# Two transformer blocks: gated conv mixer, then stick-breaking and gated linear attention

A Trainium2 kernel in raw Bass, and a series of changes to it. Each change is traced through the code, then its result is given.

The kernel runs each engine as its own instruction stream and orders the streams only by counting semaphores. Weights arrive by DMA in units of 256 columns and are split into high and low parts by the scalar and vector engines; the tensor engine accumulates tiles into the four banks `ps`, and `bank_read[k]` counts their evacuation. In the second block the tensor, scalar and vector engines walk one list, `MIXER`, which interleaves weight tiles, attention steps and the events that share the bank `aux[2]`, most of them for the gated linear attention. For that bank `aux2_filled` and `aux2_read` each rise once per event, so a fill waits until the previous contents have been read. An `o` event puts a head's output into `tA`, and the `ms` event multiplies it by an inverse root held in `tb(n % 2)` and by a Silu gate held in `yb`.

## The inputs

The reference program's inputs, by name, type and shape:

~~~text
x: float32 [1, 512, 1024]
norm_mix_g: float32 [1, 1024]
w_in: float32 [1, 1024, 7168]
b_gate: float32 [1, 2048]
norm_v_g: float32 [1, 1024]
w_s: float32 [1, 8, 128, 128]
b_s: float32 [1, 8, 128]
conv_w: float32 [1, 3, 1024]
w_proj_a: float32 [1, 1024, 1024]
w_proj_b: float32 [1, 1024, 1024]
w_out: float32 [1, 1024, 1024]
norm_ff_g: float32 [1, 1024]
w_ff1: float32 [1, 1024, 4096]
w_ff2: float32 [1, 4096, 1024]
norm_final_g: float32 [1024]
c_2: float32 [1, 1024]
w_ada_2: float32 [1, 1024, 6144]
b_ada_2: float32 [1, 6144]
g_norm1_2: float32 [1, 1024]
w_in_2: float32 [1, 1024, 3088]
w_fg2_2: float32 [1, 16, 256]
b_fg2_2: float32 [1, 256]
g_gla_out_2: float32 [1, 512]
w_out_2: float32 [1, 1024, 1024]
g_norm2_2: float32 [1, 1024]
w_up_2: float32 [1, 1024, 5632]
w_conv_2: float32 [1, 3, 5632]
b_conv_2: float32 [1, 5632]
w_down_2: float32 [1, 2816, 1024]
g_final_2: float32 [1024]
~~~

## The kernel

This version passes the check below. Parts that the changes do not touch are left out, as marked.

~~~python
from contextlib import ExitStack
import concourse.bass as bass
from concourse import mybir
P = 128
S = 512
D = 1024
KT = D // P
UNIT = 256
NBLK = S // P
EPS = 1e-6
F2 = 2816
SB_HEADS, SB_DIM = 8, 64
GLA_HEADS, DK, DV, CHUNK = 4, 64, 128, 64
NCH = S // CHUNK
RANK = 16
TAU = 16.0
NMOD = 6
F32 = mybir.dt.float32
F32R = mybir.dt.float32r
BF16 = mybir.dt.bfloat16
ALU = mybir.AluOpType
ACT = mybir.ActivationFunctionType
QUADS = [("v", 2), ("u", 2), ("ga", 2), ("pa", 2), ("cg", 2), ("xs", 2), ("bg", 2), ("gb", 2), ("pb", 2),
         ("out", 2), ("ff", 16), ("w2", 6), ("out2", 2), ("mlp", 12), ("last_up", 3), ("last_down", 2)]
FIRST = {}
for _name, _n in QUADS:
    FIRST[_name] = sum(n for _, n in QUADS[:len(FIRST)])
NQ = sum(n for _, n in QUADS)
OPERANDS = [("n1", 8), ("u", 8), ("bg", 8), ("pb", 8), ("n2", 8), ("ff", 32), ("n3", 8), ("gla", 4),
            ("n4", 8), ("mlp", 16), ("last", 6)]
MADE = {}
for _name, _n in OPERANDS:
    MADE[_name] = sum(n for _, n in OPERANDS[:len(MADE)])
VALUES = [(name, n) for name, n in OPERANDS if name != "bg"] + [("final", 8)]
VALUED = {}
for _name, _n in VALUES:
    VALUED[_name] = sum(n for _, n in VALUES[:len(VALUED)])
C_NMIX, C_BGATE, C_NV, C_CONV, C_NFF, C_C, C_NFIN = 0, 8, 24, 32, 56, 64, 72
C_BADA, C_G1, C_BFG, C_GGLA, C_G2, C_GFIN = 128, 176, 184, 186, 190, 198
C_WCONV, C_BCONV = 256, 388
F2T = 2 * F2 // P
ADA = 3 * P
N_ITEMS = 4 * SB_HEADS
Z_BOUND = 40.0
# ... lines 45 to 51 left out
    def attend(n=1):
        nonlocal step
        for _ in range(n):
            if step < N_ITEMS:
                order.append(("z", step))
            if 1 <= step <= N_ITEMS:
                order.append(("tri", step - 1))
            if 2 <= step <= N_ITEMS + 1:
                order.append(("pv", step - 2))
            step += 1
# ... lines 62 to 76 left out
MIXER = mixer_schedule()
AUX2 = {e: n for n, e in enumerate(e for e in MIXER if e[0] in ("turn_v", "fg", "turn_k", "turn_gv", "kv", "o", "ms"))}
def item(m):
    h, i = m // 4, 3 - m % 4
    return h, i, P * i, S - P * i
def build(nc, a, out):
    ctx = ExitStack()
    with ctx:
        def sb(name, cols, dt=F32, parts=P):
            return ctx.enter_context(nc.sbuf_tensor(name, [parts, cols], dt))
        def sem(name):
            return ctx.enter_context(nc.semaphore(name))
        scratch = ExitStack()
        under_hi0 = scratch.enter_context(nc.sbuf_tensor("under_hi0", [P, KT * S], F32))
        under_lo0 = scratch.enter_context(nc.sbuf_tensor("under_lo0", [P, KT * S], F32))
# ... lines 92 to 96 left out
        OP = [(hi0, lo0), (hi1, lo1)]
# ... lines 98 to 110 left out
        spread = sb("inverse_rms_diagonals", S)
        rms = sb("rms_by_token", 2 * NBLK)
        tA = [sb(f"value{j}", S) for j in range(2)]
        tB = sb("evacuated", 2 * S)
        yb = sb("conv_or_gate", 4 * S)
        shared = sb("ada_or_attention", 6 * S)
        acc = sb("ada_sums", ADA)
        stat = sb("v_stats", 3 * NBLK)
        decay = sb("decay", 2 * NCH)
        raw_gf = sb("raw_gf", KT * RANK)
        ident = sb("identity", P)
        ones = sb("ones", P)
        columns3 = sb("mean_columns", 3)
        mean_h = sb("mean_of_head", P)
        neg_one = sb("minus_ones", P)
        neg_tri = sb("minus_lower_triangle", P)
        before = sb("key_before_query", P)
        epsc = sb("eps", 1)
        ps = [ctx.enter_context(nc.psum_tensor(f"bank{k}", [P, S], F32)) for k in range(4)]
        aux = [ctx.enter_context(nc.psum_tensor(f"aux{k}", [P, S], F32)) for k in range(4)]
        gq = [mixw[:, p * S:(p + 1) * S] for p in range(2)]
        gk = [mixb[:, p * S:(p + 1) * S] for p in range(2)]
        gate_y = [under_hi0[:, (4 + p) * S:(5 + p) * S] for p in range(2)]
        gate_e = [under_hi0[:, (6 + p) * S:(7 + p) * S] for p in range(2)]
        states = under_hi0[:, 4 * S:8 * S]
        k_tok = under_lo0[:, 4 * S:6 * S]
        gf_t = under_lo0[0:RANK, 6 * S:7 * S]
        wfg = yb[0:RANK, 0:2 * P]
        E = [shared[:, j * S:(j + 1) * S] for j in range(3)]
        SP = [shared[:, (3 + j) * S:(4 + j) * S] for j in range(2)]
        later = shared[:, 5 * S:6 * S]
        ada_raw = shared[:, 0:KT * ADA]
        v_tok = kept[:, 0:4 * S]
        gv_tok = kept[:, 4 * S:8 * S]
        vec_rows = kept[:, 0:512]
        ws_rows = kept[:, 1024:2048]
        ssum3 = yb[:, 2 * S:3 * S]
        one = ones[:, 0:1]
        sq3 = [yb[:, S:2 * S], yb[:, 3 * S:4 * S]]
        mean_w, eps_mean, eps_sq = (columns3[:, n:n + 1] for n in range(3))
        def tb(j):
            return tB[:, j * S:(j + 1) * S]
        X_BANKS = [aux[3], ps[3], ps[2], ps[1]]
        def tile(buf, n):
            return buf[:, bass.ds(n * S, S)]
        def col(c, n=1):
            return table[:, bass.ds(c, n)]
        vec_loaded, ws_loaded, small_loaded = (sem(n) for n in ("vec_loaded", "ws_loaded", "small_loaded"))
        x_loaded = [sem(f"x_loaded{c}") for c in range(4)]
        consts, masks_begun = sem("consts"), sem("masks_begun")
        rows_turned, table_kept, ws_turned, ws_kept, x_turned, x_kept = (
            sem(n) for n in ("rows_turned", "table_kept", "ws_turned", "ws_kept", "x_turned", "x_kept"))
        c_ready = sem("c_ready")
        raw_landed = [sem(f"raw_landed{j}") for j in range(2)]
        w_hi_done, w_lo_done, tile_done = sem("w_hi_done"), sem("w_lo_done"), sem("tile_done")
        bank_read = [sem(f"bank_read{k}") for k in range(4)]
        value, act_hi, operand = sem("value"), sem("act_hi"), sem("operand")
        sq_done, sum_added, sq3_done, sum3_added, norm_summed, rms_done, inv_done, diag_done, norm_spread = (
            sem(n) for n in ("sq_done", "sum_added", "sq3_done", "sum3_added", "norm_summed", "rms_done", "inv_done",
                             "diag_done", "norm_spread"))
        v_turned, v_kept, v_sumsq, v_rms, v_inv, v_normed = (
            sem(n) for n in ("v_turned", "v_kept", "v_sumsq", "v_rms", "v_inv", "v_normed"))
        mixed, mix_biased, tap0, tap1, tap2 = (sem(n) for n in ("mixed", "mix_biased", "tap0", "tap1", "tap2"))
        ada_landed, ada_step, ada_turned, mod_done = (sem(n) for n in ("ada_landed", "ada_step", "ada_turned", "mod_done"))
        silu_done = sem("silu_done")
        aux2_filled, aux2_read = sem("aux2_filled"), sem("aux2_read")
        gf_zeroed, gf_hi, gf_lo = sem("gf_zeroed"), sem("gf_hi"), sem("gf_lo")
        g_abs, g_exp, g_log, g_sp, g_cum, g_rest, g_dec, k_dec, g_state, o_sq, g_inv, g_scaled = (
            sem(n) for n in ("g_abs", "g_exp", "g_log", "g_sp", "g_cum", "g_rest", "g_dec", "k_dec", "g_state",
                             "o_sq", "g_inv", "g_scaled"))
        reset_ready, gate_done = sem("reset_ready"), sem("gate_done")
        z_done, z_low, z_exp, z_log, sp_raw, sp_done, tri_done, w_exp, w_masked, pv_done, later_done = (
            sem(n) for n in ("z_done", "z_low", "z_exp", "z_log", "sp_raw", "sp_done", "tri_done", "w_exp",
                             "w_masked", "pv_done", "later_done"))
        attn_hi, attn_lo = sem("attn_hi"), sem("attn_lo")
        out_turned, out_kept, out_written = sem("out_turned"), sem("out_kept"), sem("out_written")
        block = ctx.enter_context(nc.Block())
        F = FIRST
        MIX_Q = F["w2"]
        LAST_K = (F2 - 2 * D) // P
        mixer_columns = [2 * S, 2 * S + UNIT, 0, UNIT, S, S + UNIT, 3 * S, 3 * S + UNIT,
                         4 * S, 4 * S + UNIT, 5 * S, 5 * S + UNIT]
        NORM = {name: n for n, name in enumerate(["n1", "n2", "n3", "between", "n4", "final"])}
        SUM = {name: n for n, name in enumerate(["n1", "n2", "between", "n4", "final"])}
        def rows(w):
            return w.rearrange("(k p) n -> p k n", p=P)
        @block.sync
        def _(sp):
            xt = a["x"][0].rearrange("(b p) n -> p b n", p=P)
# ... lines 200 to 203 left out
            def unit(q, j, w, row_tile, column, k_tiles=KT):
                if not (isinstance(q, int) and q == 0):
                    sp.wait_ge(w_lo_done, 4 * (q - 1) + 2 * j + 2)
                sp.dma_start(raw[j][:, 0:k_tiles * UNIT].rearrange("p (k n) -> p k n", n=UNIT),
                             rows(w)[:, bass.ds(row_tile, k_tiles), bass.ds(column, UNIT)])\
                  .then_inc(raw_landed[j], 16)
            def columns(q0, w, c0, n=2):
                with sp.Fori(0, n) as i:
                    for j in range(2):
                        unit(q0 + i, j, w, 0, c0 + 2 * UNIT * i + UNIT * j)
# ... lines 214 to 266 left out
        def _(pool):
# ... lines 268 to 282 left out
            pool.memset(neg_one[:, :], -1.0).then_inc(consts, 1)
            pool.memset(epsc[:, :], EPS).then_inc(consts, 1)
            pool.dma_start(ws_rows.rearrange("p (g j) -> p g j", g=8),
                           a["w_s"][0].rearrange("g i j -> i g j")).then_inc(ws_loaded, 16)
# ... lines 287 to 296 left out
        def _(pe):
# ... lines 298 to 314 left out
            def made(base):
                return lambda kt: pe.wait_ge(operand, base + kt + 1)
            def quads(name, op, base, n=2):
                with pe.Fori(0, n) as i:
                    for k in range(4):
                        stream_tile(F[name] + i, k, op, made(base) if k == 0 else None)
            def turn(dst, src, signal):
                for b in range(NBLK):
                    mm = pe.transpose(dst[:, b * P:(b + 1) * P], src[:, b * P:(b + 1) * P], ident[:, :])
                mm.then_inc(signal, 1)
# ... lines 325 to 336 left out
            def spread_rms(norm, bank=1):
                pe.wait_ge(diag_done, NORM[norm] + 1)
                pe.matmul(aux[bank][:, :], ones[:, :], spread[:, :], start=True, stop=True).then_inc(norm_spread, 1)
# ... lines 340 to 363 left out
            def v_turn(n):
                pe.wait_ge(bank_read[n % 4], n // 4 + 1)
                if n >= 2:
                    pe.wait_ge(v_kept, n - 1)
                turn(aux[n % 2], tb(n % 2), v_turned)
            def mix(g):
                if g == 0:
                    pe.wait_ge(ws_kept, 3)
                    pe.wait_ge(v_normed, NBLK)
                if g >= 2:
                    pe.wait_ge(mix_biased, g - 1)
                for b in range(NBLK):
                    mm = pe.matmul(aux[g % 2][:, b * P:(b + 1) * P], kept[:, b * D + g * P:b * D + (g + 1) * P],
                                   mixw[:, g * P:(g + 1) * P], start=True, stop=True)
                mm.then_inc(mixed, 1)
# ... lines 379 to 400 left out
            def ada_turn(piece):
                pe.wait_ge(ada_step, 1 + KT * piece)
                for m in range(3):
                    mm = pe.matmul(aux[3][:, bass.ds(3 * piece + m, 1)], acc[:, m * P:(m + 1) * P], one,
                                   start=True, stop=True)
                mm.then_inc(ada_turned, 1)
# ... lines 407 to 417 left out
            def fill(event, work):
                if AUX2[event] > 0:
                    pe.wait_ge(aux2_read, AUX2[event])
                work().then_inc(aux2_filled, 1)
            def turn_into_aux2(src):
                for b in range(NBLK):
                    mm = pe.transpose(aux[2][:, b * P:(b + 1) * P], src[:, b * P:(b + 1) * P], ident[:, :])
                return mm
            def low_rank():
                pe.wait_ge(gf_lo, 1)
                for kt in range(KT):
                    wh, wl = hi0[:, kt * P:(kt + 1) * P], lo0[:, kt * P:(kt + 1) * P]
                    ah, al = hi1[:, kt * S:(kt + 1) * S], lo1[:, kt * S:(kt + 1) * S]
                    pe.matmul(aux[2][:, :], wh, ah, start=(kt == 0), stop=False)
                    pe.matmul(aux[2][:, :], wh, al, start=False, stop=False)
                    mm = pe.matmul(aux[2][:, :], wl, ah, start=False, stop=(kt == KT - 1))
                return mm
# ... lines 435 to 444 left out
            def read_states(h):
                part = slice(h % 2 * DK, (h % 2 + 1) * DK)
                for n in range(NCH):
                    st = (h // 2 * NCH + n) * DV
                    mm = pe.matmul(aux[2][:, n * CHUNK:(n + 1) * CHUNK], states[part, st:st + DV],
                                   gq[h // 2][part, n * CHUNK:(n + 1) * CHUNK], start=True, stop=True)
                return mm
            for event in MIXER:
# ... lines 453 to 462 left out
                elif kind == "turn_v":
                    pe.wait_ge(bank_read[n], MIX_Q + 1)
                    fill(event, lambda: turn_into_aux2(tb(n % 2)))
                elif kind == "turn_gv":
                    pe.wait_ge(bank_read[n], MIX_Q + 5)
                    fill(event, lambda: turn_into_aux2(tb(n % 2)))
                elif kind == "fg" and n == 0:
# ... lines 470 to 485 left out
                elif kind == "z":
                    h, i, t0, width = item(n)
                    part = slice(h % 2 * SB_DIM, (h % 2 + 1) * SB_DIM)
                    if i == 3:
                        pe.wait_ge(bank_read[h // 2], MIX_Q + 3)
                    if n >= 2:
                        pe.wait_ge(w_exp, n - 1)
# ... lines 493 to 505 left out
                elif kind == "pv":
                    h, i, t0, width = item(n)
                    pe.wait_ge(w_masked, n + 1)
                    if n == 0:
                        pe.wait_ge(aux2_read, AUX2[("turn_v", 3)] + 1)
                        pe.wait_ge(x_kept, 2 * KT)
                    if i == 3 and h % 2 == 0 and h > 0:
# ... lines 513 to 517 left out
            def mixer_made(kt):
                if kt < 4:
                    pe.wait_ge(attn_lo, kt + 1)
                else:
                    pe.wait_ge(operand, MADE["gla"] + kt - 3)
# ... lines 523 to 546 left out
        def _(act):
            def weights(q, k, k_tiles=KT):
                if k % 2 == 0:
                    act.wait_ge(raw_landed[k // 2], 16 * (q + 1))
                if not (isinstance(q, int) and q == 0):
                    act.wait_ge(tile_done, 4 * (q - 1) + k + 1)
                src = raw[k // 2][:, 0:k_tiles * UNIT].rearrange("p (k n) -> p k n", n=UNIT)
                act.activation(w_hi[k][:, 0:k_tiles * P].rearrange("p (k n) -> p k n", n=P),
                               src[:, :, k % 2 * P:(k % 2 + 1) * P], ACT.Copy).then_inc(w_hi_done, 1)
            def round_operand(op, n, src, shift=None):
                if shift is None:
                    act.activation(tile(OP[op][0], n), src, ACT.Copy).then_inc(act_hi, 1)
                else:
                    act.activation(tile(OP[op][0], n), src, ACT.Identity, bias=shift).then_inc(act_hi, 1)
            def square(norm, n, slot):
                act.wait_ge(sum_added, 9 * SUM[norm] + max(n, 1))
                act.activation(tb(slot), tile(x, n), ACT.Square).then_inc(sq_done, 1)
            def norm(name, op, shift=None):
                act.preload_act_table(ACT.Sqrt)
                act.wait_ge(norm_summed, NORM[name] + 1)
                act.activation(rms[:, 0:NBLK], aux[0][:, 0:NBLK], ACT.Sqrt,
                               bias=eps_sq if name == "n3" else epsc[:, :]).then_inc(rms_done, 1)
                if op is not None:
                    for n in range(KT):
                        act.wait_ge(value, VALUED[name] + n + 1)
                        round_operand(op, n, tA[n % 2][:, :], None if shift is None else mod[:, shift + n:shift + n + 1])
            vec = vec_rows.rearrange("p (g c) -> p g c", g=4)
            def load_rows(group, row, v, n):
                act.dma_start(vec[row:row + n, group, :], v.rearrange("(r c) -> r c", c=P)).then_inc(vec_loaded, 16)
            load_rows(0, 0, a["norm_mix_g"][0], 8)
            load_rows(0, 8, a["b_gate"][0], 16)
            load_rows(0, 24, a["norm_v_g"][0], 8)
            load_rows(0, 32, a["conv_w"][0].rearrange("k n -> (k n)"), 24)
            load_rows(0, 56, a["norm_ff_g"][0], 8)
            load_rows(0, 64, a["c_2"][0], 8)
            load_rows(0, 72, a["norm_final_g"], 8)
            load_rows(1, 0, a["b_ada_2"][0], 48)
# ... lines 584 to 598 left out
            norm("n1", 0)
            act.activation(cvec[:, :], col(C_C, KT), ACT.Silu).then_inc(c_ready, 1)
            for n in range(8):
                q, k = n // 4, n % 4
                act.wait_ge(tile_done, n + 1)
                if n >= 2:
                    act.wait_ge(v_turned, n - 1)
                act.activation(tb(n % 2), ps[k][:, :], ACT.Gelu).then_inc(bank_read[k], 1)
                weights(q + 1, k)
            for n in range(8):
                q, k = F["u"] + n // 4, n % 4
                if n == 1:
# ... lines 611 to 617 left out
                    act.activation(stat[:, NBLK:2 * NBLK], stat[:, 0:NBLK], ACT.Sqrt, bias=epsc[:, :],
                                   scale=1.0 / D).then_inc(v_rms, 1)
                act.wait_ge(tile_done, 4 * q + k + 1)
                act.activation(tile(gates, n), ps[k][:, :], ACT.Gelu).then_inc(bank_read[k], 1)
                weights(q + 1, k)
                if n >= 3:
# ... lines 624 to 628 left out
            def phase(name, work, n=2):
                with act.Fori(0, n) as i:
                    for k in range(4):
                        q = F[name] + i
                        act.wait_ge(tile_done, 4 * q + k + 1)
                        work(4 * i + k, q, k)
                        weights(q + 1, k)
            def sigmoid(c0):
                return lambda n, q, k: act.activation(tile(gates, n), ps[k][:, :], ACT.Sigmoid,
                                                      bias=col(c0 + n)).then_inc(bank_read[k], 1)
            def to_operand(op):
                def work(n, q, k):
                    act.wait_ge(bank_read[k], q + 1)
                    round_operand(op, n, tA[k % 2][:, :])
                return work
            def scale_last_tap(n, q, k):
                act.wait_ge(bank_read[k], q + 1)
                act.activation(tile(gates, n), tA[k % 2][:, :], ACT.Copy, scale=col(C_CONV + 2 * KT + n)).then_inc(tap0, 1)
            def projected(n, q, k):
                act.wait_ge(value, VALUED["pb"] + n + 1)
                round_operand(0, n, tA[k % 2][:, :])
            def square_x(name):
                def work(n, q, k):
                    act.wait_ge(bank_read[k], q + 1)
                    act.wait_ge(sum_added, 9 * SUM[name] + n)
                    act.activation(tb(k % 2), tile(x, n), ACT.Square).then_inc(sq_done, 1)
                return work
            nothing = lambda n, q, k: None
            phase("ga", sigmoid(C_BGATE))
            phase("pa", nothing)
            phase("cg", lambda n, q, k: act.activation(tile(gates, n), ps[k][:, :], ACT.Copy).then_inc(bank_read[k], 1))
            phase("xs", scale_last_tap)
            phase("bg", to_operand(1))
# ... lines 662 to 665 left out
            def ff_chunk(c, last):
                for part in range(2):
                    with act.Fori(0, 2) as i:
                        for k in range(4):
                            q = F["ff"] + 4 * c + 2 * part + i
                            act.wait_ge(tile_done, 4 * q + k + 1)
                            if part == 0:
                                n = KT * c + 4 * i + k
                                act.wait_ge(operand, MADE["ff"] + n - 1)
                                act.activation(tb(k % 2), ps[k][:, :], ACT.Relu).then_inc(bank_read[k], 1)
                                act.wait_ge(bank_read[k], q + 1)
                                act.activation(tA[k % 2][:, :], tb(k % 2), ACT.Square).then_inc(value, 1)
                                act.wait_ge(value, VALUED["ff"] + n + 1)
                                round_operand(0, 4 * i + k, tA[k % 2][:, :])
                            elif last:
                                square_x("between")(4 * i + k, q, k)
                                act.wait_ge(sum3_added, 4 * i + k)
                                act.activation(sq3[k % 2], tile(x, 4 * i + k), ACT.Square,
                                               scale=col(C_NFIN + 4 * i + k)).then_inc(sq3_done, 1)
                            weights(q + 1, k)
            with act.Fori(0, 3) as c:
                ff_chunk(c, False)
            ff_chunk(3, True)
            act.wait_ge(small_loaded, 48)
            act.wait_ge(gf_zeroed, 2)
            act.activation(hi0[:, 0:KT * P].rearrange("p (k n) -> p k n", n=P)[:, :, 0:RANK],
                           raw_gf[:, :].rearrange("p (k n) -> p k n", n=RANK), ACT.Copy).then_inc(gf_hi, 1)
            norm("n3", 1, 0)
            for event in MIXER:
                kind, n = event
                if kind == "part":
                    if n[2] < KT:
                        continue
                    kind, n = "tile", n[0]
                if kind == "tile":
                    q, k = MIX_Q + n // 4, n % 4
                    if n == 2:
                        norm("between", None)
                        act.preload_act_table_set("natural_log_exp_and_others")
                    act.wait_ge(tile_done, 4 * q + k + 1)
                    if n < 4 or 16 <= n < 20:
                        if n < 4 and n >= 2:
                            act.wait_ge(aux2_filled, AUX2[("turn_v", n - 2)] + 1)
                        if n >= 18:
                            act.wait_ge(aux2_filled, AUX2[("turn_gv", n - 18)] + 1)
                        act.activation(tb(n % 2), ps[k][:, :], ACT.Copy).then_inc(bank_read[k], 1)
                    elif n < 8:
                        act.activation(tile(gates, n - 4), ps[k][:, :], ACT.Copy, scale=SB_DIM ** -0.5).then_inc(bank_read[k], 1)
                    elif n < 12:
                        act.activation(tile(gates, n - 4), ps[k][:, :], ACT.Copy).then_inc(bank_read[k], 1)
                    elif n < 14:
                        act.activation(gq[n - 12], ps[k][:, :], ACT.Copy, scale=DK ** -0.5).then_inc(bank_read[k], 1)
                    elif n < 16:
                        act.activation(gk[n - 14], ps[k][:, :], ACT.Copy).then_inc(bank_read[k], 1)
                    else:
                        act.activation(yb[:, (n - 20) * S:(n - 19) * S], ps[k][:, :], ACT.Copy).then_inc(bank_read[k], 1)
                    weights(q + 1, k)
                    if n in (21, 23):
                        for g in (n - 21, n - 20):
                            act.wait_ge(bank_read[g], MIX_Q + 6)
                        y = yb[:, (n - 21) * S:(n - 19) * S]
                        act.activation(y, y, ACT.Silu).then_inc(gate_done, 1)
                        act.preload_act_table_set("natural_log_exp_and_others")
                elif kind == "fg" and n > 0:
                    p = n - 1
                    act.wait_ge(g_abs, p + 1)
                    act.activation(gate_e[p], gate_e[p], ACT.Exp, scale=-1.0).then_inc(g_exp, 1)
                    act.wait_ge(g_exp, p + 1)
                    act.activation(gate_e[p], gate_e[p], ACT.Ln, bias=one).then_inc(g_log, 1)
                    act.wait_ge(g_rest, p + 1)
                    act.activation(decay[:, p * NCH:(p + 1) * NCH], gate_e[p][:, CHUNK - 1:S:CHUNK], ACT.Exp,
                                   scale=-1.0 / TAU).then_inc(g_dec, 1)
                    act.activation(gate_y[p], gate_y[p], ACT.Exp, scale=-1.0 / TAU).then_inc(g_dec, 1)
                elif kind == "o":
                    act.wait_ge(aux2_filled, AUX2[event] + 1)
                    act.activation(tb(n % 2), aux[2][:, :], ACT.Square).then_inc(o_sq, 1)
                elif kind == "ms":
                    act.wait_ge(aux2_filled, AUX2[event] + 1)
                    act.activation(tb(n % 2), aux[2][:, :], ACT.Ln, bias=epsc[:, :]).then_inc(aux2_read, 1)
                    act.wait_ge(aux2_read, AUX2[event] + 1)
                    act.activation(tb(n % 2), tb(n % 2), ACT.Exp, scale=-0.5).then_inc(g_inv, 1)
                    act.wait_ge(value, VALUED["gla"] + n + 1)
                    round_operand(0, 4 + n, tA[n % 2][:, :])
                elif kind == "z":
                    width = item(n)[3]
                    e = E[n % 3][:, 0:width]
                    act.wait_ge(z_low, n + 1)
                    act.activation(e, e, ACT.Exp).then_inc(z_exp, 1)
                    act.wait_ge(z_exp, n + 1)
                    act.activation(e, e, ACT.Ln, bias=one).then_inc(z_log, 1)
                elif kind == "tri":
                    width = item(n)[3]
                    act.wait_ge(tri_done, n + 1)
                    act.activation(E[n % 3][:, 0:width], aux[n % 2][:, 0:width], ACT.Exp).then_inc(w_exp, 1)
                elif kind == "pv" and n % 8 == 7:
                    act.wait_ge(pv_done, n + 1)
                    act.activation(tile(hi0, n // 8), aux[3][:, :], ACT.Copy).then_inc(attn_hi, 1)
            phase("out2", square_x("n4"))
            norm("n4", 1, 3 * KT)
            def up_tile(q, k, val, n, conv_count, silu_count, value_count):
                ct = val if k < 2 else F2T // 2 + val
                act.activation(yb[:, k * S:(k + 1) * S], ps[k][:, :], ACT.Identity, bias=col(C_BCONV + ct),
                               scale=col(C_WCONV + 2 * F2T + ct)).then_inc(tap0, 1)
                return ct
            def up(q, i, c0, value_base, k_next=KT):
                for k in range(4):
                    act.wait_ge(tile_done, 4 * q + k + 1)
                    up_tile(q, k, c0 + k % 2, None, None, None, None)
                    weights(q + 1, k, k_next)
                    if k >= 2:
                        act.wait_ge(bank_read[k], q + 1)
                        act.activation(tb(k - 2), yb[:, k * S:(k + 1) * S], ACT.Silu).then_inc(silu_done, 1)
                        act.wait_ge(value, value_base + k - 1)
                        round_operand(0, 2 * i + k - 2, tA[k - 2][:, :])
# ... lines 780 to 793 left out
            for n in range(KT):
                act.wait_ge(out_turned, n + 1)
                act.activation(gates[:, :].rearrange("p (b n) -> p b n", b=NBLK)[:, :, n * P:(n + 1) * P],
                               aux[2 + n % 2][:, :].rearrange("p (b n) -> p b n", b=NBLK), ACT.Copy).then_inc(out_kept, 1)
        @block.vector
        def _(dve):
            def weights(q, k, k_tiles=KT):
                dve.wait_ge(w_hi_done, 4 * q + k + 1)
                src = raw[k // 2][:, 0:k_tiles * UNIT].rearrange("p (k n) -> p k n", n=UNIT)
                dve.tensor_tensor(w_lo[k][:, 0:k_tiles * P].rearrange("p (k n) -> p k n", n=P),
                                  src[:, :, k % 2 * P:(k % 2 + 1) * P],
                                  w_hi[k][:, 0:k_tiles * P].bitcast(F32).rearrange("p (k n) -> p k n", n=P),
                                  ALU.subtract).then_inc(w_lo_done, 1)
            def rest(op, n, src, made_before, shift=None):
                dve.wait_ge(act_hi, made_before + 1)
                hi, lo = tile(OP[op][0], n).bitcast(F32), tile(OP[op][1], n)
                if shift is None:
                    dve.tensor_tensor(lo, src, hi, ALU.subtract).then_inc(operand, 1)
                else:
                    dve.scalar_tensor_tensor(out=lo, in0=src, scalar=shift, in1=hi, op0=ALU.add,
                                             op1=ALU.subtract).then_inc(operand, 1)
                dve.wait_ge(operand, made_before + 1)
            def clear_sum():
                dve.memset(ssum[:, :], 0.0).then_inc(sum_added, 1)
            def add_square(name, n, slot):
                count = SUM[name]
                dve.wait_ge(sq_done, 8 * count + n + 1)
                dve.wait_ge(sum_added, 9 * count + n + 1)
                dve.tensor_tensor(ssum[:, :], ssum[:, :], tb(slot), ALU.add).then_inc(sum_added, 1)
            def invert_rms(name):
                dve.wait_ge(rms_done, NORM[name] + 1)
                dve.reciprocal(rms[:, NBLK:2 * NBLK], rms[:, 0:NBLK]).then_inc(inv_done, 1)
                dve.wait_ge(inv_done, NORM[name] + 1)
                dve.tensor_tensor(spread[:, :].rearrange("p (b n) -> p b n", b=NBLK),
                                  ident[:, :].unsqueeze(1).to_broadcast([P, NBLK, P]),
                                  rms[:, NBLK:2 * NBLK].unsqueeze(2).to_broadcast([P, NBLK, P]),
                                  ALU.mult).then_inc(diag_done, 1)
                dve.wait_ge(norm_spread, NORM[name] + 1)
            def norm(name, op, gain, shift=None):
                invert_rms(name)
                def split(n):
                    rest(op, n, tA[n % 2][:, :], MADE[name] + n, None if shift is None else mod[:, shift + n:shift + n + 1])
                for n in range(KT):
                    if op is None and n >= 2:
                        dve.wait_ge(out_turned, n - 1)
                    dve.scalar_tensor_tensor(out=tA[n % 2][:, :], in0=tile(x, n), scalar=gain(n), in1=aux[1][:, :],
                                             op0=ALU.mult, op1=ALU.mult).then_inc(value, 1)
                    if op is not None and n >= 1:
                        split(n - 1)
                if op is not None:
                    split(KT - 1)
# ... lines 845 to 867 left out
            def keep_v(n):
                dve.wait_ge(v_turned, n + 1)
                dve.tensor_copy(kept[:, :].rearrange("p (b n) -> p b n", b=NBLK)[:, :, n * P:(n + 1) * P],
                                aux[n % 2][:, :].rearrange("p (b n) -> p b n", b=NBLK)).then_inc(v_kept, 1)
            def mixed_value(g):
# ... lines 873 to 876 left out
                dve.scalar_tensor_tensor(out=tA[g % 2][:, :].rearrange("p (b n) -> p b n", b=NBLK),
                                         in0=aux[g % 2][:, :].rearrange("p (b n) -> p b n", b=NBLK),
                                         scalar=col(C_NV + g), in1=bias, op0=ALU.mult, op1=ALU.add).then_inc(mix_biased, 1)
                dve.wait_ge(mix_biased, g + 1)
                dve.wait_ge(bank_read[g % 4], F["u"] + g // 4 + 1)
# ... lines 882 to 889 left out
            for n in range(8):
# ... lines 891 to 893 left out
                if n == 1:
                    dve.wait_ge(v_rms, 1)
                    dve.reciprocal(stat[:, 2 * NBLK:3 * NBLK], stat[:, NBLK:2 * NBLK]).then_inc(v_inv, 1)
                    dve.wait_ge(v_inv, 1)
                    for b in range(NBLK):
# ... lines 899 to 915 left out
            def product(dst, src):
                def work(n, q, k):
                    dve.tensor_tensor(dst(n, k), ps[k][:, :], src(n), ALU.mult).then_inc(bank_read[k], 1)
                return work
            def to_value(n, k):
                return tA[k % 2][:, :]
            def taps(n, q, k):
                z, y = tA[k % 2], gates
                for j, (ready, signal) in enumerate(((tap0, tap1), (tap1, tap2))):
                    dve.wait_ge(ready, n + 1)
                    d = j + 1
                    yv = y[:, bass.ds(n * S + d, S - d)]
                    dve.scalar_tensor_tensor(out=yv, in0=z[:, 0:S - d], scalar=col(C_CONV + (1 - j) * KT + n), in1=yv,
                                             op0=ALU.mult, op1=ALU.add).then_inc(signal, 1)
                dve.wait_ge(tap2, n + 1)
            def gate_conv(n, q, k):
                dve.wait_ge(tap2, n + 1)
                product(to_value, lambda m: tile(gates, m))(n, q, k)
            def add_kept(n, q, k):
                dve.wait_ge(bank_read[k], q + 1)
                dve.tensor_tensor(tA[k % 2][:, :], tA[k % 2][:, :], tile(kept, n), ALU.add).then_inc(value, 1)
                rest(0, n, tA[k % 2][:, :], MADE["pb"] + n)
            def grow_x(n, q, k):
                dve.tensor_tensor(tile(x, n), tile(x, n), ps[k][:, :], ALU.add).then_inc(bank_read[k], 1)
            phase("ga", None)
            phase("pa", product(lambda n, k: tile(kept, n), lambda n: tile(gates, n)))
# ... lines 942 to 1010 left out
            def keep_turned(event, dst):
                dve.wait_ge(aux2_filled, AUX2[event] + 1)
                dve.tensor_copy(dst, aux[2][:, :].rearrange("p (b n) -> p b n", b=NBLK)).then_inc(aux2_read, 1)
            def softplus_gate(p, event):
                y, e = gate_y[p], gate_e[p]
                dve.wait_ge(aux2_filled, AUX2[event] + 1)
                dve.tensor_scalar(y, aux[2][:, :], col(C_BFG + p), -1.0, ALU.add, ALU.mult).then_inc(aux2_read, 1)
                dve.wait_ge(aux2_read, AUX2[event] + 1)
                dve.scalar_tensor_tensor(out=e, in0=y, scalar=-1.0, in1=y, op0=ALU.mult, op1=ALU.max).then_inc(g_abs, 1)
                dve.wait_ge(g_log, p + 1)
                dve.scalar_tensor_tensor(out=y, in0=y, scalar=0.0, in1=e, op0=ALU.max, op1=ALU.add).then_inc(g_sp, 1)
                dve.wait_ge(g_sp, p + 1)
                dve.wait_ge(reset_ready, 2)
                dve.tensor_tensor_scan(e, spread[:, :], y, 0.0, ALU.mult, ALU.add).then_inc(g_cum, 1)
                dve.wait_ge(g_cum, p + 1)
# ... lines 1026 to 1029 left out
            for event in MIXER:
# ... lines 1031 to 1035 left out
                if kind == "tile":
                    weights(MIX_Q + n // 4 + 1, n % 4)
                    if n == 1:
                        invert_rms("between")
                        for d in range(KT):
                            dve.scalar_tensor_tensor(out=tile(x, d), in0=tile(x, d), scalar=col(C_NFIN + d),
                                                     in1=aux[3][:, :], op0=ALU.mult, op1=ALU.mult).then_inc(x_kept, 1)
                        dve.memset(spread[:, :], 1.0).then_inc(reset_ready, 1)
                        dve.wait_ge(reset_ready, 1)
                        dve.memset(spread[:, 0:S:CHUNK], 0.0).then_inc(reset_ready, 1)
                elif kind == "turn_v":
                    keep_turned(event, v_tok.rearrange("p (b n) -> p b n", b=NBLK)[:, :, n * P:(n + 1) * P])
                elif kind == "turn_gv":
                    keep_turned(event, gv_tok.rearrange("p (b n) -> p b n", b=NBLK)[:, :, n * P:(n + 1) * P])
                elif kind == "turn_k":
                    dve.wait_ge(g_dec, 2 * n + 2)
                    dve.wait_ge(bank_read[2 + n], MIX_Q + 4)
                    dve.tensor_tensor(gate_y[n], gk[n], gate_y[n], ALU.mult).then_inc(k_dec, 1)
                    keep_turned(event, k_tok.rearrange("p (b n) -> p b n", b=NBLK)[:, :, n * P:(n + 1) * P])
                elif kind == "fg" and n == 0:
                    dve.wait_ge(aux2_filled, AUX2[event] + 1)
                    dve.tensor_copy(gf_t, aux[2][0:RANK, :]).then_inc(aux2_read, 1)
                elif kind == "fg":
                    softplus_gate(n - 1, event)
                elif kind == "kv":
                    pair, par = n // 2, n % 2
                    dve.wait_ge(aux2_filled, AUX2[event] + 1)
                    dst = states[:, pair * NCH * DV:(pair + 1) * NCH * DV].rearrange("p (b c n) -> p b c n", c=2, n=DV)
                    dve.tensor_copy(dst[:, :, par, :], aux[2][:, :].rearrange("p (b n) -> p b n", b=NBLK)).then_inc(aux2_read, 1)
                    if par == 1:
                        dve.wait_ge(aux2_read, AUX2[event] + 1)
                        for c in range(1, NCH):
                            st = (pair * NCH + c) * DV
                            if c > 1:
                                dve.wait_ge(g_state, (NCH - 1) * pair + c - 1)
                            dve.scalar_tensor_tensor(out=states[:, st:st + DV], in0=states[:, st - DV:st],
                                                     scalar=decay[:, pair * NCH + c:pair * NCH + c + 1],
                                                     in1=states[:, st:st + DV], op0=ALU.mult, op1=ALU.add).then_inc(g_state, 1)
                elif kind == "o":
                    dve.wait_ge(o_sq, n + 1)
                    dve.tensor_scalar(tA[n % 2][:, :], aux[2][:, :], col(C_GGLA + n), None, ALU.mult).then_inc(aux2_read, 1)
                elif kind == "ms":
                    dve.wait_ge(g_inv, n + 1)
                    dve.tensor_tensor(tA[n % 2][:, :], tA[n % 2][:, :], tb(n % 2), ALU.mult).then_inc(g_scaled, 1)
                    dve.wait_ge(g_scaled, n + 1)
                    dve.wait_ge(gate_done, n // 2 + 1)
                    dve.tensor_tensor(tA[n % 2][:, :], tA[n % 2][:, :], yb[:, n * S:(n + 1) * S], ALU.mult).then_inc(value, 1)
                    rest(0, 4 + n, tA[n % 2][:, :], MADE["gla"] + n)
                elif kind == "z":
                    h, i, t0, width = item(n)
                    e, zb = E[n % 3][:, 0:width], aux[n % 2][:, 0:width]
                    dve.wait_ge(z_done, n + 1)
                    if n >= 3:
                        dve.wait_ge(pv_done, n - 2)
                    dve.tensor_scalar(e, zb, Z_BOUND, None, ALU.min).then_inc(z_low, 1)
                    dve.wait_ge(z_log, n + 1)
                    if n >= 2:
                        dve.wait_ge(tri_done, n - 1)
                    dve.tensor_tensor(SP[n % 2][:, 0:width], zb, e, ALU.max).then_inc(sp_raw, 1)
                    dve.wait_ge(sp_raw, n + 1)
                    dve.tensor_tensor(SP[n % 2][:, 0:P], SP[n % 2][:, 0:P], before[:, :], ALU.mult).then_inc(sp_done, 1)
                elif kind == "tri":
                    h, i, t0, width = item(n)
                    if i > 0:
# ... lines 1100 to 1112 left out
            def grow_scaled(s):
                def work(n, q, k):
                    dve.scalar_tensor_tensor(out=tile(x, n), in0=ps[k][:, :], scalar=scales[:, bass.ds(s * KT + n, 1)],
                                             in1=tile(x, n), op0=ALU.mult, op1=ALU.add).then_inc(bank_read[k], 1)
                return work
            phase("out2", grow_scaled(2), lambda n, q, k: add_square("n4", n, k % 2))
            norm("n4", 1, lambda n: scales[:, KT + n:KT + n + 1], 3 * KT)
            def up(q, i, c0, done, made_base, k_next=KT):
                for k in range(4):
                    ct = c0 + k % 2 + (F2T // 2 if k >= 2 else 0)
                    y = yb[:, k * S:(k + 1) * S]
                    dve.wait_ge(tap0, KT + 4 * done + k + 1)
                    dve.scalar_tensor_tensor(out=y[:, 1:S], in0=ps[k][:, 0:S - 1], scalar=col(C_WCONV + F2T + ct),
# ... lines 1126 to 1157 left out
INPUTS = ["x", "norm_mix_g", "w_in", "b_gate", "norm_v_g", "w_s", "b_s", "conv_w", "w_proj_a", "w_proj_b", "w_out",
          "norm_ff_g", "w_ff1", "w_ff2", "norm_final_g", "c_2", "w_ada_2", "b_ada_2", "g_norm1_2", "w_in_2", "w_fg2_2", "b_fg2_2",
          "g_gla_out_2", "w_out_2", "g_norm2_2", "w_up_2", "w_conv_2", "b_conv_2", "w_down_2", "g_final_2"]
def kernel(**inputs):
# ... lines 1162 to 1166 left out
    for name in INPUTS:
        array = np.ascontiguousarray(inputs[name])
        arrays[f"in_{name}"] = array
        aps[name] = nc.dram_tensor(f"in_{name}", array.shape, mybir.dt.from_np(array.dtype), kind="ExternalInput").ap()
    out = nc.dram_tensor("out", (1, S, D), F32, kind="ExternalOutput").ap()
# ... lines 1172 to 1175 left out
~~~

## The check

Each version is built for the chip and then run in the instruction-level simulator with its race detector on. The run must end, and the outputs must be finite and agree with the reference within bounds. A version can fail by a data race (a PSUM bank conflict among them), a semaphore race, a deadlock, NaN or inf, wrong values, a read of memory that it has not written, or a refusal by the build. The simulator fills memory that was never written with NaN and refuses most reads of bytes that still belong to an earlier tile.

## Change 1, to the kernel above

This one passes the check and is taken as given; a later change starts from it.

~~~diff
--- before.py
+++ after.py
@@ -126,6 +126,7 @@
         neg_tri = sb("minus_lower_triangle", P)
         before = sb("key_before_query", P)
         epsc = sb("eps", 1)
+        root = sb("unused_root", 1)[:, :]
         ps = [ctx.enter_context(nc.psum_tensor(f"bank{k}", [P, S], F32)) for k in range(4)]
         aux = [ctx.enter_context(nc.psum_tensor(f"aux{k}", [P, S], F32)) for k in range(4)]
         gq = [mixw[:, p * S:(p + 1) * S] for p in range(2)]
@@ -178,7 +179,7 @@
         g_abs, g_exp, g_log, g_sp, g_cum, g_rest, g_dec, k_dec, g_state, o_sq, g_inv, g_scaled = (
             sem(n) for n in ("g_abs", "g_exp", "g_log", "g_sp", "g_cum", "g_rest", "g_dec", "k_dec", "g_state",
                              "o_sq", "g_inv", "g_scaled"))
-        reset_ready, gate_done = sem("reset_ready"), sem("gate_done")
+        reset_ready = sem("reset_ready")
         z_done, z_low, z_exp, z_log, sp_raw, sp_done, tri_done, w_exp, w_masked, pv_done, later_done = (
             sem(n) for n in ("z_done", "z_low", "z_exp", "z_log", "sp_raw", "sp_done", "tri_done", "w_exp",
                              "w_masked", "pv_done", "later_done"))
@@ -562,7 +563,7 @@
                 act.wait_ge(sum_added, 9 * SUM[norm] + max(n, 1))
                 act.activation(tb(slot), tile(x, n), ACT.Square).then_inc(sq_done, 1)
             def norm(name, op, shift=None):
-                act.preload_act_table(ACT.Sqrt)
+                act.activation(root, epsc[:, :], ACT.Sqrt)
                 act.wait_ge(norm_summed, NORM[name] + 1)
                 act.activation(rms[:, 0:NBLK], aux[0][:, 0:NBLK], ACT.Sqrt,
                                bias=eps_sq if name == "n3" else epsc[:, :]).then_inc(rms_done, 1)
@@ -701,7 +702,6 @@
                     q, k = MIX_Q + n // 4, n % 4
                     if n == 2:
                         norm("between", None)
-                        act.preload_act_table_set("natural_log_exp_and_others")
                     act.wait_ge(tile_done, 4 * q + k + 1)
                     if n < 4 or 16 <= n < 20:
                         if n < 4 and n >= 2:
@@ -718,14 +718,8 @@
                     elif n < 16:
                         act.activation(gk[n - 14], ps[k][:, :], ACT.Copy).then_inc(bank_read[k], 1)
                     else:
-                        act.activation(yb[:, (n - 20) * S:(n - 19) * S], ps[k][:, :], ACT.Copy).then_inc(bank_read[k], 1)
+                        act.activation(yb[:, (n - 20) * S:(n - 19) * S], ps[k][:, :], ACT.Silu).then_inc(bank_read[k], 1)
                     weights(q + 1, k)
-                    if n in (21, 23):
-                        for g in (n - 21, n - 20):
-                            act.wait_ge(bank_read[g], MIX_Q + 6)
-                        y = yb[:, (n - 21) * S:(n - 19) * S]
-                        act.activation(y, y, ACT.Silu).then_inc(gate_done, 1)
-                        act.preload_act_table_set("natural_log_exp_and_others")
                 elif kind == "fg" and n > 0:
                     p = n - 1
                     act.wait_ge(g_abs, p + 1)
@@ -741,9 +735,7 @@
                     act.activation(tb(n % 2), aux[2][:, :], ACT.Square).then_inc(o_sq, 1)
                 elif kind == "ms":
                     act.wait_ge(aux2_filled, AUX2[event] + 1)
-                    act.activation(tb(n % 2), aux[2][:, :], ACT.Ln, bias=epsc[:, :]).then_inc(aux2_read, 1)
-                    act.wait_ge(aux2_read, AUX2[event] + 1)
-                    act.activation(tb(n % 2), tb(n % 2), ACT.Exp, scale=-0.5).then_inc(g_inv, 1)
+                    act.activation(tb(n % 2), aux[2][:, :], ACT.Sqrt, bias=epsc[:, :]).then_inc(aux2_read, 1)
                     act.wait_ge(value, VALUED["gla"] + n + 1)
                     round_operand(0, 4 + n, tA[n % 2][:, :])
                 elif kind == "z":
@@ -1075,10 +1067,12 @@
                     dve.wait_ge(o_sq, n + 1)
                     dve.tensor_scalar(tA[n % 2][:, :], aux[2][:, :], col(C_GGLA + n), None, ALU.mult).then_inc(aux2_read, 1)
                 elif kind == "ms":
+                    dve.wait_ge(aux2_read, AUX2[event] + 1)
+                    dve.reciprocal(tb(n % 2), tb(n % 2)).then_inc(g_inv, 1)
                     dve.wait_ge(g_inv, n + 1)
                     dve.tensor_tensor(tA[n % 2][:, :], tA[n % 2][:, :], tb(n % 2), ALU.mult).then_inc(g_scaled, 1)
                     dve.wait_ge(g_scaled, n + 1)
-                    dve.wait_ge(gate_done, n // 2 + 1)
+                    dve.wait_ge(bank_read[n], MIX_Q + 6)
                     dve.tensor_tensor(tA[n % 2][:, :], tA[n % 2][:, :], yb[:, n * S:(n + 1) * S], ALU.mult).then_inc(value, 1)
                     rest(0, 4 + n, tA[n % 2][:, :], MADE["gla"] + n)
                 elif kind == "z":
~~~

## Change 2, to the kernel above

~~~diff
--- before.py
+++ after.py
@@ -1075,6 +1075,8 @@
                     dve.wait_ge(o_sq, n + 1)
                     dve.tensor_scalar(tA[n % 2][:, :], aux[2][:, :], col(C_GGLA + n), None, ALU.mult).then_inc(aux2_read, 1)
                 elif kind == "ms":
+                    dve.wait_ge(aux2_read, AUX2[event] + 1)
+                    dve.reciprocal(tb(n % 2), tb(n % 2)).then_inc(g_inv, 1)
                     dve.wait_ge(g_inv, n + 1)
                     dve.tensor_tensor(tA[n % 2][:, :], tA[n % 2][:, :], tb(n % 2), ALU.mult).then_inc(g_scaled, 1)
                     dve.wait_ge(g_scaled, n + 1)
~~~

The change adds to the vector engine's `ms` branch a wait on `aux2_read` and an in-place `reciprocal` of `tb(n % 2)` that increments `g_inv`. Two things are to be checked: whether `tb(n % 2)` is accessed by one engine at a time between `aux2_read` and `g_inv`, and whether `g_inv` at `n + 1` means that `tb(n % 2)` holds the inverse root of item `n`.

On the scalar engine `ACT.Ln` writes `tb(n % 2)` and raises `aux2_read` to `AUX2[event] + 1`. `act.wait_ge(aux2_read, AUX2[event] + 1)` then releases `ACT.Exp`, which reads and rewrites the same 512 columns. The added lines make the vector engine wait for that same count before its `reciprocal`, which also works on `tb(n % 2)` in place.

The end of `ACT.Ln` therefore opens both instructions at once. `ACT.Exp` waits for nothing that follows the `reciprocal`, and the `reciprocal` waits for nothing that follows `ACT.Exp`. Already for item 0 one engine reads the buffer `evacuated` while the other writes it.

Both instructions raise `g_inv`, so four items give 8 increments against waits for 1 to 4, and item 0's wait for 1 is met by either. `ACT.Exp` with `scale=-0.5` had already made the inverse root, which a reciprocal after it undoes. This second fault shows only at the multiply, which stands behind the `reciprocal` on the vector queue, so the unordered pair is met first: a data race.

Verdict: it fails with a data race.

Result: the version failed with a data race.

~~~text
RaceCondition: Single-core race (core 0)
READ(evacuated) without proper synchronization with prior op WRITE(evacuated) which is DVE instruction #774, but this READ is only synchronized with DVE instructions through #771.
Prior Instruction I-8569 : DVE Reciprocal wait:S[aux2_read]>=20 out=[dt.float32@evacuated_set:[[1024, 128], [1, 512]]] in=[dt.float32@evacuated_set:[[1024, 128], [1, 512]]]  update:S[g_inv]++1
Current Instruction I-6045 : ACT Activation wait:S[aux2_read]>=20 out=[dt.float32@evacuated_set:[[1024, 128], [1, 512]]] in=[dt.float32@evacuated_set:[[1024, 128], [1, 512]], 0, -0.5, 0] func=ActivationFunctionType.Exp  update:S[g_inv]++1
~~~

## Change 3, on top of change 1

~~~diff
--- before.py
+++ after.py
@@ -735,7 +735,9 @@
                     act.activation(tb(n % 2), aux[2][:, :], ACT.Square).then_inc(o_sq, 1)
                 elif kind == "ms":
                     act.wait_ge(aux2_filled, AUX2[event] + 1)
-                    act.activation(tb(n % 2), aux[2][:, :], ACT.Sqrt, bias=epsc[:, :]).then_inc(aux2_read, 1)
+                    act.activation(tb(n % 2), aux[2][:, :], ACT.Ln, bias=epsc[:, :]).then_inc(aux2_read, 1)
+                    act.wait_ge(aux2_read, AUX2[event] + 1)
+                    act.activation(tb(n % 2), tb(n % 2), ACT.Exp, scale=-0.5).then_inc(g_inv, 1)
                     act.wait_ge(value, VALUED["gla"] + n + 1)
                     round_operand(0, 4 + n, tA[n % 2][:, :])
                 elif kind == "z":
~~~

The change replaces the scalar engine's `ACT.Sqrt` in `ms` with `ACT.Ln`, a wait on `aux2_read`, and an in-place `ACT.Exp` that increments `g_inv`. Two things are to be checked: whether each `ms` event raises `g_inv` exactly once, after `tb(n % 2)` is final, and whether the `ACT.Exp` and the vector `reciprocal` on `tb(n % 2)` are ordered by a semaphore.

In the version it starts from, `ACT.Sqrt` leaves the root in `tb(n % 2)`, and the vector engine's `dve.reciprocal(tb(n % 2), tb(n % 2)).then_inc(g_inv, 1)` inverts it. That line stays, and the new `ACT.Exp` also ends in `.then_inc(g_inv, 1)`. Four `ms` events now give 8 increments against waits for 1 to 4. Item 0's wait for 1 is met by whichever instruction ends first, while the other may still rewrite the slot. Neither order leaves the inverse root: `ACT.Exp` alone makes it, and a reciprocal before or after spoils it.

`ACT.Ln` raises `aux2_read` to `AUX2[event] + 1`. Exactly that count is awaited by the scalar engine before `ACT.Exp` and by the vector engine before the `reciprocal`. The waits on `value` and on `g_inv` stand behind these two instructions and order neither against the other.

So at item 0 `ACT.Exp` reads `evacuated` while the `reciprocal` writes it. The multiply that would use the wrong count comes after the `reciprocal` on the vector queue, so the data race is met first.

Verdict: it fails with a data race.

Result: the version failed with a data race.

~~~text
RaceCondition: Single-core race (core 0)
READ(evacuated) without proper synchronization with prior op WRITE(evacuated) which is DVE instruction #774, but this READ is only synchronized with DVE instructions through #771.
Prior Instruction I-8560 : DVE Reciprocal wait:S[aux2_read]>=20 out=[dt.float32@evacuated_set:[[1024, 128], [1, 512]]] in=[dt.float32@evacuated_set:[[1024, 128], [1, 512]]]  update:S[g_inv]++1
Current Instruction I-6040 : ACT Activation wait:S[aux2_read]>=20 out=[dt.float32@evacuated_set:[[1024, 128], [1, 512]]] in=[dt.float32@evacuated_set:[[1024, 128], [1, 512]], 0, -0.5, 0] func=ActivationFunctionType.Exp  update:S[g_inv]++1
~~~

## Change 4, to the kernel above

~~~diff
--- before.py
+++ after.py
@@ -1078,7 +1078,7 @@
                     dve.wait_ge(g_inv, n + 1)
                     dve.tensor_tensor(tA[n % 2][:, :], tA[n % 2][:, :], tb(n % 2), ALU.mult).then_inc(g_scaled, 1)
                     dve.wait_ge(g_scaled, n + 1)
-                    dve.wait_ge(gate_done, n // 2 + 1)
+                    dve.wait_ge(gate_done, 1)
                     dve.tensor_tensor(tA[n % 2][:, :], tA[n % 2][:, :], yb[:, n * S:(n + 1) * S], ALU.mult).then_inc(value, 1)
                     rest(0, 4 + n, tA[n % 2][:, :], MADE["gla"] + n)
                 elif kind == "z":
~~~

The change makes the vector engine's `ms` branch wait for `gate_done` to reach 1 for every `n`, where it waited for `n // 2 + 1`. Two things are to be checked: whether `gate_done` at 1 covers the Silu of `yb` slices 0 and 1, and whether the Silu of slices 2 and 3 is ordered before their `ms` reads by another wait, such as that on `g_inv`.

At tile 21 the scalar engine's Silu covers `yb[:, (n - 21) * S:(n - 19) * S]`, which is slices 0 and 1, and raises `gate_done`; tile 23 does the same for slices 2 and 3. For items 0 and 1 the old count `n // 2 + 1` is already 1, so their wait is unchanged and covers their slices. Only items 2 and 3 drop from 2 to 1.

In the kernel above, the scalar engine's `ms` 2 stops at `act.wait_ge(value, VALUED["gla"] + n + 1)`, which the vector engine raises only after `gate_done` is 2. Tile 23 gives the second increment on that same scalar queue. Placed behind `ms` 2 it would close a circle, yet that kernel ends; so `MIXER`, untouched here, puts tile 23 first.

The Trainium skill's page on PSUM states that ScalarE's queue is strict FIFO and that engine updates fire on completion. The second Silu thus precedes item 2's `ACT.Ln`, whose `aux2_read` releases `ACT.Exp`. `dve.wait_ge(g_inv, n + 1)`, at 3 or 4, orders that Silu before both gate reads.

Verdict: it passes the check.

Result: the version passed the check.
